# Decoder step: pooling layer and sliding-window attention layer, prompt and sample tokens

A Trainium2 kernel in Tile, and a series of changes to it. Each change is traced through the code, then its result is given.

The kernel runs six phases over three token chunks, each either a pooling layer (`phase_a`) or a sliding-window attention layer with sinks (`phase_b`), and each phase ends in `project` and a layer norm. Weights come from one flat list made by `build_stream`: `next_unit` hands them out by position, loads up to two units ahead into three `raw` slots, and splits each unit into high and low `F32R` halves for three-matmul products. The layer norm is the generator `ln_gen`, advanced by `tick` between the matmuls of the following phase, or by the closing `self.tick(100)` for the last one. Tiles come from tagged pools with fixed slot counts, and semaphores follow from the tracked reads and writes of each tile. A few buffers such as `tB`, `kT` and `V` exist once and are reused in place.

## The inputs

The reference program's inputs, by name, type and shape:

~~~text
x_prompt: float32 [1, 1024, 2048]
x_sample: float32 [8, 1, 2048]
state_pool: float32 [1, 8, 15, 2048]
cache_k: float32 [8, 128, 4, 64]
cache_v: float32 [8, 128, 4, 64]
w_in_a: float32 [1, 2048, 4096]
w_grp_a: float32 [1, 4, 512, 512]
scale_a: float32 [1, 2048]
w_out_a: float32 [1, 2048, 2048]
w_kv: float32 [2048, 512]
w_in_b: float32 [1, 2048, 4096]
sinks_b: float32 [1, 32]
w_out_b: float32 [1, 2048, 2048]
ln_g: float32 [2, 2048]
ln_b: float32 [2, 2048]
~~~

## The kernel

This version passes the check below.

~~~python
from contextlib import ExitStack
import numpy as np
import concourse.bass as bass
import concourse.tile as tile
from concourse import mybir
from concourse._compat import with_exitstack
F32 = mybir.dt.float32
F32R = mybir.dt.float32r
I32 = mybir.dt.int32
AF = mybir.ActivationFunctionType
ALU = mybir.AluOpType
AX = mybir.AxisListType
P = 128
D = 2048
NK = D // P
SEQ = 1024
NDEC = 8
PAST = 8192
WINDOWS = (2, 4, 8, 16)
NST = 15
NH = 32
NKV = 4
HD = 64
ALPHA = 4 ** 0.25
EPS = 1e-5
NEG = -1e30
TMAX = 384
CHUNKS = ((0, 384, 384), (3, 384, 384), (6, 256, 264))
PHASES = (("a", 0), ("a", 1), ("b", 0), ("a", 2), ("b", 1), ("b", 2))
C_SCALE, C_GA, C_BA, C_GB, C_BB, C_SINK, C_SDEC = 0, 16, 32, 48, 64, 80, 112
N_PRM = 116
K_ID, K_MC, K_MP, K_J, K_RC = 0, 128, 256, 384, 512
N_CST = 512 + 4 * NST
class Kern:
    def __init__(self, ctx, tc, io):
        self.tc, self.nc, self.io = tc, tc.nc, io
        nc = tc.nc
        pool = lambda name, **kw: ctx.enter_context(tc.tile_pool(name=name, **kw))
        self.one = pool("one", bufs=1)
        self.rawp = pool("rawp", bufs=3)
        self.wp = pool("wp", bufs=4)
        self.actp = pool("actp", bufs=66)
        self.ep = pool("ep", bufs=6)
        self.fp = pool("fp", bufs=6)
        self.lnp = pool("lnp", bufs=5)
        self.khp = pool("khp", bufs=1)
        self.smp = pool("smp", bufs=2)
        self.dram = pool("dram", bufs=1, space=bass.MemoryType.DRAM)
        self.psd = pool("psd", bufs=3, space=bass.MemoryType.PSUM)
        self.pss = pool("pss", bufs=1, space=bass.MemoryType.PSUM)
        self.pso = pool("pso", bufs=2, space=bass.MemoryType.PSUM)
        one = self.one
        self.prm = one.tile([P, N_PRM], F32, name="prm")
        self.cst = one.tile([P, N_CST], F32, name="cst")
        self.mki = one.tile([P, P], I32, name="mki")
        self.nsink = one.tile([P, NH], F32, name="nsink")
        self.carry = one.tile([P, NK, NST], F32, name="carry")
        self.kT = one.tile([P, 2, P + TMAX], F32, name="kT")
        self.V = one.tile([P, 4, 256], F32, name="V")
        self.rtab = one.tile([P, 2, TMAX], F32, name="rtab")
        self.tB = one.tile([P, TMAX], F32, name="tB")
        self.ln = None
        self.hd = [None] * 3
        self.n = 0
    def nm(self, s):
        self.n += 1
        return f"{s}_{self.n}"
    def act(self, dt):
        return self.actp.tile([P, TMAX], dt, tag="act", name=self.nm("act"))
    def f(self):
        return self.fp.tile([P, NST + TMAX], F32, tag="f", name=self.nm("f"))
    def psO(self):
        return self.pso.tile([P, 512], F32, tag="O", name=self.nm("pO"))
    def build_stream(self):
        io = self.io
        w = []
        for kind, _ in PHASES:
            if kind == "a":
                for g in range(4):
                    w += [io["wia"][4 * g + i] for i in range(4)]
                    w += [io["wia"][16 + 4 * g + i] for i in range(4)]
                    w.append(io["wg"][g])
                w += [io["woa"][m] for m in range(NK)]
            else:
                w += [io["wk"][0], io["wk"][1], io["wv"][0], io["wv"][1]]
                w += [io["wib"][0], io["wib"][1]]
                for t in range(16):
                    w.append(io["wib"][16 + t])
                    if t < 14:
                        w.append(io["wib"][t + 2])
                w += [io["wob"][m] for m in range(NK)]
        self.units = w
        self.raws, self.splits, self.pos = {}, {}, 0
    def raw_tile(self):
        return self.rawp.tile([P, D], F32, tag="raw", name=self.nm("raw"))
    def w_dma(self, i):
        if i < len(self.units) and i not in self.raws:
            r = self.raw_tile()
            if i == 0:
                for h in range(2):
                    s = slice(h * 1024, (h + 1) * 1024)
                    self.nc.sync.dma_start(r[:, s], self.units[i][:, s])
            else:
                self.nc.sync.dma_start(r[:], self.units[i])
            self.raws[i] = r
    def w_split(self, i):
        if i < len(self.units) and i not in self.splits:
            nc = self.nc
            r = self.raws[i]
            out = []
            for h in range(2):
                s = slice(h * 1024, (h + 1) * 1024)
                hi = self.wp.tile([P, 1024], F32R, tag="wh", name=self.nm("wh"))
                lo = self.wp.tile([P, 1024], F32R, tag="wl", name=self.nm("wl"))
                nc.scalar.copy(hi[:], r[:, s])
                nc.vector.tensor_sub(lo[:], r[:, s], hi[:].bitcast(F32))
                out.append((hi, lo))
            self.splits[i] = out
    def next_unit(self):
        i = self.pos
        self.pos += 1
        self.w_dma(i)
        self.w_dma(i + 1)
        self.w_split(i)
        self.w_dma(i + 2)
        self.w_split(i + 1)
        return self.splits[i]
    def dense(self, ps, unit, koff, mov, T):
        nc = self.nc
        n = len(mov)
        for k, (xh, xl) in enumerate(mov):
            kk = koff + k
            wh, wl = unit[kk // 8]
            s = slice((kk % 8) * P, (kk % 8 + 1) * P)
            nc.tensor.matmul(ps[:, :T], wh[:, s], xh, start=(k == 0), stop=False)
            nc.tensor.matmul(ps[:, :T], wh[:, s], xl, start=False, stop=False)
            nc.tensor.matmul(ps[:, :T], wl[:, s], xh, start=False, stop=(k == n - 1))
    def dense_x(self, T):
        unit = self.next_unit()
        ps = self.psd.tile([P, 512], F32, tag="D", name=self.nm("pD"))
        self.dense(ps, unit, 0, [(h[:, :T], l[:, :T]) for h, l in self.x], T)
        self.tick(2)
        return ps
    def tick(self, n):
        if self.ln is not None:
            for _ in range(n):
                if next(self.ln, 1):
                    self.ln = None
                    break
    def split(self, hi, lo, src):
        self.nc.scalar.copy(hi, src)
        self.nc.vector.tensor_sub(lo, src, hi.bitcast(F32))
    def x_dma(self, src, j, T):
        r = self.raw_tile()
        v = r[:, : 4 * T].rearrange("p (k t) -> p k t", k=4)
        self.nc.sync.dma_start(v, src[:, 4 * j : 4 * j + 4, :])
        return v
    def x_split(self, v, j, T, gate=None):
        for i in range(4):
            hi, lo = self.act(F32R), self.act(F32R)
            ins = self.nc.scalar.copy(hi[:, :T], v[:, i, :])
            self.nc.vector.tensor_sub(lo[:, :T], v[:, i, :], hi[:, :T].bitcast(F32))
            if gate is not None:
                self.tc.add_manual_dep(
                    ins.ins,
                    gate.ins.name,
                    mybir.DependencyInfo(mybir.DependencyClass.Sync, mybir.DependencyReason.DATA),
                    reason="slot order",
                )
            self.xnew.append((hi, lo))
    def ln_gen(self, pre, acc, T, gc, bc, out):
        nc = self.nc
        J = self.cst[:, K_J : K_J + P]
        lt = lambda: self.lnp.tile([P, TMAX], F32, tag="ln", name=self.nm("ln"))
        ps = self.psO()
        nc.tensor.matmul(ps[:, :T], J, acc[:, :T], start=True, stop=True)
        mu = lt()
        nc.scalar.copy(mu[:, :T], ps[:, :T])
        yield 0
        acc2 = lt()
        for m in range(NK):
            nc.vector.tensor_sub(pre[m][:, :T], pre[m][:, :T], mu[:, :T])
            if m == 0:
                nc.scalar.activation(acc2[:, :T], pre[m][:, :T], AF.Square)
            else:
                sq = lt()
                nc.scalar.activation(sq[:, :T], pre[m][:, :T], AF.Square)
                nc.gpsimd.tensor_add(acc2[:, :T], acc2[:, :T], sq[:, :T])
            yield 0
        ps = self.psO()
        nc.tensor.matmul(ps[:, :T], J, acc2[:, :T], start=True, stop=True)
        v, r, q = lt(), lt(), lt()
        nc.vector.tensor_scalar(v[:, :T], ps[:, :T], EPS, None, op0=ALU.add)
        nc.scalar.activation(r[:, :T], v[:, :T], AF.Sqrt)
        nc.vector.reciprocal(r[:, :T], r[:, :T])
        nc.vector.tensor_mul(q[:, :T], r[:, :T], r[:, :T])
        nc.vector.tensor_mul(q[:, :T], q[:, :T], v[:, :T])
        nc.vector.tensor_scalar(q[:, :T], q[:, :T], -0.5, 1.5, op0=ALU.mult, op1=ALU.add)
        nc.vector.tensor_mul(r[:, :T], r[:, :T], q[:, :T])
        yield 0
        for m in range(NK):
            nc.vector.tensor_mul(pre[m][:, :T], pre[m][:, :T], r[:, :T])
            nc.scalar.activation(
                pre[m][:, :T],
                pre[m][:, :T],
                AF.Identity,
                bias=self.prm[:, bc + m : bc + m + 1],
                scale=self.prm[:, gc + m : gc + m + 1],
            )
            nc.sync.dma_start(out[:, m, :], pre[m][:, :T])
            yield 0
    def project(self, G, T, nxt):
        nc = self.nc
        pre, acc = [], None
        self.xnew = []
        mov = [(h[:, :T], l[:, :T]) for h, l in G]
        held = {}
        for m in range(NK):
            unit = self.next_unit()
            if nxt is not None:
                src, Tn = nxt
                if m in (6, 13):
                    held[m] = self.x_dma(src, len(held), Tn)
            ps = self.psd.tile([P, 512], F32, tag="D", name=self.nm("pD"))
            self.dense(ps, unit, 0, mov, T)
            self.tick(2)
            xh, xl = self.x[m]
            pm = self.act(F32)
            nc.vector.scalar_tensor_tensor(
                pm[:, :T], xh[:, :T].bitcast(F32), ALPHA, ps[:, :T], op0=ALU.mult, op1=ALU.add
            )
            gate = nc.vector.scalar_tensor_tensor(
                pm[:, :T], xl[:, :T].bitcast(F32), ALPHA, pm[:, :T], op0=ALU.mult, op1=ALU.add
            )
            pre.append(pm)
            if m == 1:
                acc = self.lnp.tile([P, TMAX], F32, tag="ln", name=self.nm("ln"))
                nc.gpsimd.tensor_add(acc[:, :T], pre[0][:, :T], pm[:, :T])
            elif m > 1:
                nc.gpsimd.tensor_add(acc[:, :T], acc[:, :T], pm[:, :T])
            if nxt is not None:
                if m == 7:
                    self.x_split(held[6], 0, Tn, gate)
                elif m == 14:
                    self.x_split(held[13], 1, Tn, gate)
                elif m == 15:
                    for j in (2, 3):
                        self.x_split(self.x_dma(src, j, Tn), j, Tn, gate)
        self.x = self.xnew
        return pre, acc
    def phase_a(self, c):
        nc, io = self.nc, self.io
        _, Tp, T = CHUNKS[c]
        prm, cst = self.prm, self.cst
        G = []
        for g, w in enumerate(WINDOWS):
            ext = None
            if T > Tp:
                ext = self.one.tile([P, 4, NDEC, 16], F32, tag="dk", name=self.nm("ext"))
                nc.sync.dma_start(ext[:], io["st"][:, 4 * g : 4 * g + 4])
            dd = []
            for i in range(4):
                m = 4 * g + i
                ps = self.dense_x(T)
                U = self.f()
                nc.gpsimd.tensor_copy(U[:, :NST], self.carry[:, m, :])
                nc.scalar.copy(U[:, NST : NST + Tp], ps[:, :Tp])
                nc.gpsimd.tensor_copy(self.carry[:, m, :], U[:, Tp : Tp + NST])
                if ext is not None:
                    nc.vector.tensor_copy(ext[:, i, :, 15], ps[:, Tp:T])
                s = self.f()
                src, step = U, 1
                while step < w:
                    lo = NST - w + 2 * step
                    nc.vector.tensor_add(
                        s[:, lo : NST + Tp], src[:, lo : NST + Tp], src[:, lo - step : NST + Tp - step]
                    ) if src is U else None
                    if src is not U:
                        s2 = self.f()
                        nc.vector.tensor_add(
                            s2[:, lo : NST + Tp], src[:, lo : NST + Tp], src[:, lo - step : NST + Tp - step]
                        )
                        s = s2
                    src = s
                    step *= 2
                if c == 0:
                    o = K_RC + g * NST
                    nc.vector.tensor_mul(
                        s[:, NST : NST + w - 1], s[:, NST : NST + w - 1], cst[:, o : o + w - 1]
                    )
                nc.vector.scalar_tensor_tensor(
                    s[:, NST : NST + Tp], s[:, NST : NST + Tp], 1.0 / w, U[:, NST : NST + Tp],
                    op0=ALU.mult, op1=ALU.subtract,
                )
                if ext is not None:
                    sd = self.smp.tile([P, NDEC], F32, tag="sd", name=self.nm("sd"))
                    nc.vector.tensor_reduce(sd[:], ext[:, i, :, 16 - w : 16], axis=AX.X, op=ALU.add)
                    nc.vector.scalar_tensor_tensor(
                        s[:, NST + Tp : NST + T], sd[:], 1.0 / w, ext[:, i, :, 15],
                        op0=ALU.mult, op1=ALU.subtract,
                    )
                d = self.ep.tile([P, 2, TMAX], F32R, tag="e", name=self.nm("d"))
                self.split(d[:, 0, :T], d[:, 1, :T], s[:, NST : NST + T])
                dd.append((d[:, 0, :T], d[:, 1, :T]))
            if ext is not None:
                nc.sync.dma_start(io["nps"][:, 4 * g : 4 * g + 4], ext[:])
            sgs = []
            for i in range(4):
                if i % 2 == 0:
                    sg2 = self.ep.tile([P, 2, TMAX], F32, tag="e", name=self.nm("sg"))
                ps = self.dense_x(T)
                nc.scalar.activation(sg2[:, i % 2, :T], ps[:, :T], AF.Silu)
                sgs.append(sg2[:, i % 2, :T])
            unit = self.next_unit()
            for j in range(4):
                m = 4 * g + j
                ps = self.psd.tile([P, 512], F32, tag="D", name=self.nm("pD"))
                self.dense(ps, unit, 4 * j, dd, T)
                gf = self.f()
                nc.vector.scalar_tensor_tensor(
                    gf[:, :T], ps[:, :T], prm[:, C_SCALE + m : C_SCALE + m + 1], sgs[j],
                    op0=ALU.mult, op1=ALU.mult,
                )
                gh, gl = self.act(F32R), self.act(F32R)
                self.split(gh[:, :T], gl[:, :T], gf[:, :T])
                G.append((gh, gl))
        if T > Tp:
            nc.sync.dma_start(io["npp"], self.carry[:])
        return G
    def rope(self, ps, T, out):
        nc = self.nc
        qf = self.f()
        nc.scalar.copy(qf[:, :T], ps[:, :T])
        for h in range(2):
            for a in range(2):
                i0, o0 = h * 64 + a * 32, h * 64 + 32 - a * 32
                nc.gpsimd.tensor_mul(
                    self.tB[o0 : o0 + 8, :T], qf[i0 : i0 + 8, :T], self.rtab[i0 : i0 + 8, 1, :T]
                )
        nc.vector.tensor_mul(out, ps[:, :T], self.rtab[:, 0, :T])
        nc.vector.tensor_add(out, out, self.tB[:, :T])
    def kv_proj(self, c):
        nc, io = self.nc, self.io
        _, Tp, T = CHUNKS[c]
        nb = Tp // P
        if c == 0:
            nc.gpsimd.memset(self.kT[:, :, 0:P], 0.0)
            nc.gpsimd.memset(self.V[:, 0, :], 0.0)
        else:
            nc.gpsimd.tensor_copy(self.kT[:, :, 0:P], self.kT[:, :, TMAX : TMAX + P])
            nc.gpsimd.tensor_copy(self.V[:, 0, :], self.V[:, 3, :])
        nc.sync.dma_start(self.rtab[:, :, :T], io[f"rt{c}"])
        dec = T > Tp
        if dec:
            self.kdec = self.one.tile([P, 2, NDEC], F32, tag="kdec", name="kdec")
        for pr in range(2):
            ps = self.dense_x(T)
            if dec:
                kf = self.f()
                self.rope(ps, T, kf[:, :T])
                nc.gpsimd.tensor_copy(self.kT[:, pr, P : P + Tp], kf[:, :Tp])
                nc.gpsimd.tensor_copy(self.kdec[:, pr, :], kf[:, Tp:T])
            else:
                self.rope(ps, T, self.kT[:, pr, P : P + Tp])
        ps = self.pss.tile([P, 3, 512], F32, tag="S", name=self.nm("pS"))
        starts = [b * P for b in range(nb)] + ([T - P] if dec else [])
        for u in range(2):
            unit = self.next_unit()
            for k in range(8):
                xh, xl = self.x[u * 8 + k]
                wh, wl = unit[k // 4]
                s = slice((k % 4) * 256, (k % 4 + 1) * 256)
                first, last = u == 0 and k == 0, u == 1 and k == 7
                for b, t0 in enumerate(starts):
                    o = ps[:, b, :256]
                    nc.tensor.matmul(o, xh[:, t0 : t0 + P], wh[:, s], start=first, stop=False)
                    nc.tensor.matmul(o, xl[:, t0 : t0 + P], wh[:, s], start=False, stop=False)
                    nc.tensor.matmul(o, xh[:, t0 : t0 + P], wl[:, s], start=False, stop=last)
            self.tick(2)
        nc.vector.tensor_copy(self.V[:, 1 : 1 + nb, :], ps[:, :nb, :256])
        if dec:
            self.vd = self.one.tile([P, 256], F32, tag="vd", name="vd")
            nc.scalar.copy(self.vd[96:P, :], ps[96:P, 2, :256])
            nc.sync.dma_start(io["nkp"], self.kT[:, :, nb * P : (nb + 1) * P])
            nc.sync.dma_start(io["nvp"], self.V[:, nb, :])
    def dec_pair(self, pr):
        nc, io = self.nc, self.io
        dk = self.one.tile([P, NDEC, P], F32, tag="dk", name=self.nm("dk"))
        dv = self.one.tile([P, NDEC, P], F32, tag="dv", name=self.nm("dv"))
        nc.sync.dma_start(dk[:], io["ck"][pr])
        nc.sync.dma_start(dv[:], io["cv"][pr])
        nc.gpsimd.tensor_copy(dk[:, :, P - 1], self.kdec[:, pr, :])
        for b in range(NDEC):
            nc.sync.dma_start(
                dv[P - 1 : P, b, :], self.vd[P - NDEC + b : P - NDEC + b + 1, pr * P : (pr + 1) * P]
            )
        nc.sync.dma_start(io["nks"][pr], dk[:])
        nc.sync.dma_start(io["nvs"][pr], dv[:])
        return dk, dv
    def kv_stack(self, kv, Tp):
        nc = self.nc
        r = (kv % 2) * 64
        n = P + Tp
        KH = self.khp.tile([P, P + TMAX], F32R, tag="kh", name=self.nm("kh"))
        KL = self.khp.tile([P, P + TMAX], F32R, tag="kl", name=self.nm("kl"))
        src = self.kT[r : r + 64, kv // 2, :n]
        for h in (r, 64 - r):
            nc.scalar.copy(KH[h : h + 64, :n], src)
        for h in (r, 64 - r):
            nc.vector.tensor_sub(KL[h : h + 64, :n], src, KH[r : r + 64, :n].bitcast(F32))
        return KH, KL
    def q_tile(self, t, c):
        nc = self.nc
        _, Tp, T = CHUNKS[c]
        ps = self.dense_x(T)
        q = self.f()
        self.rope(ps, T, q[:, :T])
        qs = self.ep.tile([P, 2, TMAX], F32R, tag="e", name=self.nm("qs"))
        nc.scalar.copy(qs[0:64, 0, :Tp], q[0:64, :Tp])
        nc.scalar.copy(qs[64:P, 1, :Tp], q[64:P, :Tp])
        nc.vector.tensor_sub(qs[64:P, 0, :Tp], q[0:64, :Tp], qs[0:64, 0, :Tp].bitcast(F32))
        nc.vector.tensor_sub(qs[0:64, 1, :Tp], q[64:P, :Tp], qs[64:P, 1, :Tp].bitcast(F32))
        if T > Tp:
            kv = t // 4
            r = (kv % 2) * 64
            if t % 4 == 0:
                self.qd[kv] = self.smp.tile([P, NDEC, 8], F32, tag="qd", name=self.nm("qd"))
            for j in range(2):
                nc.vector.tensor_copy(
                    self.qd[kv][r : r + 64, :, 2 * (t % 4) + j], q[64 * j : 64 * j + 64, Tp:T]
                )
        return qs
    def softmax(self, t, c, qs):
        nc = self.nc
        _, Tp, T = CHUNKS[c]
        nb = Tp // P
        KH, KL = self.kst
        ps = self.pss.tile([P, 3, 512], F32, tag="S", name=self.nm("pS"))
        for b in range(nb):
            for j in range(2):
                o = ps[:, b, j * 256 : j * 256 + 256]
                lh = qs[:, j, b * P : (b + 1) * P]
                nc.tensor.matmul(o, lh, KH[:, b * P : b * P + 256], start=True, stop=False)
                nc.tensor.matmul(o, lh, KL[:, b * P : b * P + 256], start=False, stop=True)
        sc = self.ep.tile([P, 2 * TMAX], F32, tag="e", name=self.nm("sc"))
        n2 = 2 * nb
        s4 = sc[:, : n2 * P].rearrange("p (b j k) -> p b j k", b=nb, j=2)
        s3 = sc[:, : n2 * P].rearrange("p (i k) -> p i k", k=P)
        p4 = ps[:, :nb, :].rearrange("p b (j k) -> p b j k", j=2)
        b0 = 0
        if c == 0:
            nc.gpsimd.memset(s3[:, 0:2, :], NEG)
            b0 = 1
        nc.scalar.copy(s4[:, b0:], p4[:, b0:, :, 0:P])
        nc.vector.copy_predicated(
            s4, self.mki[:, None, None, :].to_broadcast([P, nb, 2, P]), p4[:, :, :, P : 2 * P]
        )
        sm = lambda: self.smp.tile([P, 6], F32, tag="sm", bufs=10, name=self.nm("sm"))
        mx, nm, es, rs = sm(), sm(), sm(), sm()
        nc.vector.tensor_reduce(mx[:, :n2], s3, axis=AX.X, op=ALU.max)
        v3 = lambda a: a[:, :n2].rearrange("p (b j) -> p b j", j=2)
        nsk = self.nsink[:, None, 2 * t : 2 * t + 2].to_broadcast([P, nb, 2])
        nc.vector.scalar_tensor_tensor(v3(nm), v3(mx), -0.125, nsk, op0=ALU.mult, op1=ALU.min)
        nc.vector.tensor_tensor(v3(es), v3(nm), nsk, op=ALU.subtract)
        nc.scalar.activation(es[:, :n2], es[:, :n2], AF.Exp)
        for i in range(n2):
            nc.scalar.activation(
                s3[:, i, :], s3[:, i, :], AF.Exp, bias=nm[:, i : i + 1], scale=0.125,
                accum_out=rs[:, i : i + 1],
            )
        nc.vector.tensor_add(rs[:, :n2], rs[:, :n2], es[:, :n2])
        nc.vector.reciprocal(rs[:, :n2], rs[:, :n2])
        nc.vector.tensor_mul(s3, s3, rs[:, :n2, None].to_broadcast([P, n2, P]))
        return sc
    def gate_tile(self, t, c):
        nc = self.nc
        _, Tp, T = CHUNKS[c]
        ps = self.dense_x(T)
        th = self.f()
        nc.scalar.activation(th[:, :T], ps[:, :T], AF.Tanh, scale=0.5)
        nc.vector.scalar_tensor_tensor(
            th[:, :T], th[:, :T], 1.0, ps[:, :T], op0=ALU.add, op1=ALU.mult
        )
        if T > Tp:
            kv = t // 4
            if t % 4 == 0:
                self.sgd[kv] = self.smp.tile([P, 4, NDEC], F32, tag="sgd", name=self.nm("sgd"))
            nc.gpsimd.tensor_copy(self.sgd[kv][:, t % 4, :], th[:, Tp:T])
        return th
    def attend(self, t, c, sc, sg):
        nc = self.nc
        _, Tp, T = CHUNKS[c]
        nb = Tp // P
        kv = t // 4
        cst = self.cst
        mc = cst[:, None, K_MC : K_MC + P].to_broadcast([P, nb, P])
        mp = cst[:, None, K_MP : K_MP + P].to_broadcast([P, nb, P])
        PC = self.ep.tile([P, 2, TMAX], F32, tag="e", name=self.nm("pc"))
        PP = self.ep.tile([P, 2, TMAX], F32, tag="e", name=self.nm("pp"))
        for j in range(2):
            pt = self.psO()
            for b in range(nb):
                i = 2 * b + j
                nc.tensor.transpose(
                    pt[:, b * P : (b + 1) * P], sc[:, i * P : (i + 1) * P], cst[:, K_ID : K_ID + P]
                )
            p3 = pt[:, :Tp].rearrange("p (b k) -> p b k", k=P)
            nc.vector.tensor_mul(PC[:, j, :Tp].rearrange("p (b k) -> p b k", k=P), p3, mc)
            nc.vector.tensor_mul(PP[:, j, :Tp].rearrange("p (b k) -> p b k", k=P), p3, mp)
        o = self.psO()
        vs = slice(kv * HD, (kv + 1) * HD)
        for b in range(nb):
            bs = slice(b * P, (b + 1) * P)
            prev = not (c == 0 and b == 0)
            for j in range(2):
                nc.tensor.matmul(
                    o[64 * j : 64 * j + 64, bs], self.V[:, b + 1, vs], PC[:, j, bs], start=True, stop=not prev
                )
            if prev:
                for j in range(2):
                    nc.tensor.matmul(
                        o[64 * j : 64 * j + 64, bs], self.V[:, b, vs], PP[:, j, bs], start=False, stop=True
                    )
        a = self.f()
        nc.vector.scalar_tensor_tensor(
            a[:, :Tp], o[:, :Tp], 0.5, sg[:, :Tp], op0=ALU.mult, op1=ALU.mult
        )
        ah, al = self.act(F32R), self.act(F32R)
        self.split(ah[:, :Tp], al[:, :Tp], a[:, :Tp])
        self.A.append((ah, al))
        if T > Tp and t % 4 == 3:
            self.decode(kv, Tp, T)
    def decode(self, kv, Tp, T):
        nc = self.nc
        r = (kv % 2) * 64
        dk, dv = self.dkv
        qd, sgd = self.qd[kv], self.sgd[kv]
        ident = self.cst[:, K_ID : K_ID + P]
        w = lambda: self.smp.tile([P, P], F32, tag="dw", name=self.nm("dw"))
        ps = self.psO()
        for b in range(NDEC):
            nc.tensor.matmul(
                ps[:, 8 * b : 8 * b + 8], dk[r : r + 64, b, :], qd[r : r + 64, b, :], start=True, stop=True
            )
        st = w()
        nc.vector.tensor_copy(st[:, :64], ps[:, :64])
        ps = self.psO()
        nc.tensor.transpose(ps[:64, :P], st[:, :64], ident)
        s = w()
        nc.vector.tensor_copy(s[:64, :], ps[:64, :P])
        sm = lambda: self.smp.tile([P, 1], F32, tag="s1", bufs=6, name=self.nm("s1"))
        mx, es, rs = sm(), sm(), sm()
        sk = self.prm[:64, C_SDEC + kv : C_SDEC + kv + 1]
        nc.vector.tensor_reduce(mx[:64], s[:64, :], axis=AX.X, op=ALU.max)
        nc.vector.scalar_tensor_tensor(mx[:64], mx[:64], 0.125, sk, op0=ALU.mult, op1=ALU.max)
        nc.vector.tensor_sub(es[:64], sk, mx[:64])
        nc.vector.tensor_scalar(mx[:64], mx[:64], -1.0, None, op0=ALU.mult)
        nc.scalar.activation(es[:64], es[:64], AF.Exp)
        nc.scalar.activation(s[:64, :], s[:64, :], AF.Exp, bias=mx[:64], scale=0.125, accum_out=rs[:64])
        nc.vector.tensor_add(rs[:64], rs[:64], es[:64])
        nc.vector.reciprocal(rs[:64], rs[:64])
        nc.vector.tensor_scalar(s[:64, :], s[:64, :], rs[:64], None, op0=ALU.mult)
        ps = self.psO()
        nc.tensor.transpose(ps[:, :64], s[:64, :], ident[:64, :64])
        pd = w()
        nc.vector.tensor_copy(
            pd[:, :64].rearrange("p (b j t) -> p b j t", b=NDEC, j=2),
            ps[:, :64].rearrange("p (b t j) -> p b j t", b=NDEC, j=2),
        )
        po = self.psO()
        for b in range(NDEC):
            for j in range(2):
                nc.tensor.matmul(
                    po[64 * j : 64 * j + 64, 4 * b : 4 * b + 4],
                    dv[:, b, r : r + 64],
                    pd[:, 8 * b + 4 * j : 8 * b + 4 * j + 4],
                    start=True,
                    stop=True,
                )
        a = w()
        a3 = a[:, :32].rearrange("p (t b) -> p t b", t=4)
        nc.vector.scalar_tensor_tensor(
            a3, po[:, :32].rearrange("p (b t) -> p t b", t=4), 0.5, sgd[:], op0=ALU.mult, op1=ALU.mult
        )
        for i in range(4):
            ah, al = self.A[4 * kv + i]
            self.split(ah[:, Tp:T], al[:, Tp:T], a3[:, i, :])
    def phase_b(self, c):
        _, Tp, T = CHUNKS[c]
        self.A, self.qd, self.sgd = [], {}, {}
        self.kv_proj(c)
        qs = {0: self.q_tile(0, c)}
        wait = None
        for t in range(16):
            if t % 4 == 0:
                self.kst = self.kv_stack(t // 4, Tp)
            if CHUNKS[c][2] > Tp and t % 8 == 2:
                self.dkv = self.dec_pair(t // 8)
            if t < 15:
                qs[t + 1] = self.q_tile(t + 1, c)
            if wait is not None:
                self.attend(*wait)
            sc = self.softmax(t, c, qs.pop(t))
            sg = self.gate_tile(t, c)
            wait = (t, c, sc, sg)
        self.attend(*wait)
        return self.A
    def run(self):
        nc, io = self.nc, self.io
        self.build_stream()
        self.w_dma(0)
        T0 = CHUNKS[0][2]
        self.xnew = []
        xs = [self.x_dma(io["x0"], 0, T0), self.x_dma(io["x0"], 1, T0)]
        nc.sync.dma_start(self.prm[:], io["prm"])
        nc.sync.dma_start(self.cst[:], io["cst"])
        nc.sync.dma_start(self.mki[:], io["mki"])
        self.w_split(0)
        for j in range(4):
            if j >= 2:
                xs.append(self.x_dma(io["x0"], j, T0))
            self.x_split(xs[j], j, T0)
        self.x = self.xnew
        nc.gpsimd.memset(self.carry[:], 0.0)
        nc.gpsimd.memset(self.tB[:], 0.0)
        nc.vector.tensor_scalar(
            self.nsink[:], self.prm[:, C_SINK : C_SINK + NH], -1.0, None, op0=ALU.mult
        )
        for i, (kind, c) in enumerate(PHASES):
            T = CHUNKS[c][2]
            G = self.phase_a(c) if kind == "a" else self.phase_b(c)
            self.tick(100)
            nxt = None
            if i + 1 < len(PHASES):
                nk, ncx = PHASES[i + 1]
                nxt = (io[f"x{ncx}"] if nk == "a" else self.hd[ncx], CHUNKS[ncx][2])
            pre, acc = self.project(G, T, nxt)
            if kind == "a":
                self.hd[c] = self.dram.tile([P, NK, T], F32, tag=f"h{c}", name=f"h{c}")
                self.ln = self.ln_gen(pre, acc, T, C_GA, C_BA, self.hd[c])
            else:
                self.ln = self.ln_gen(pre, acc, T, C_GB, C_BB, io[f"y{c}"])
        self.tick(100)
@with_exitstack
def tile_decoder_step(ctx: ExitStack, tc: tile.TileContext, io: dict):
    Kern(ctx, tc, io).run()
_PERM = np.concatenate([np.arange(0, 8), np.arange(16, 40), np.arange(8, 16), np.arange(40, 64)])
def _m_tiles(w):
    k, m = w.shape
    return np.ascontiguousarray(
        w.reshape(k // P, P, m // P, P).transpose(2, 1, 0, 3).reshape(m // P, P, -1)
    )
def _head_perm(n):
    return (np.arange(n)[:, None] * HD + _PERM[None, :]).reshape(-1)
def _cols(v):
    return v.reshape(NK, P).T
def _rope_tables():
    f = np.float32
    inv = (f(500000.0) ** (-np.arange(0, 16, 2, dtype=f) / f(16))).astype(f)
    out = []
    for b0, Tp, T in CHUNKS:
        pos = np.concatenate([np.arange(b0 * P, b0 * P + Tp), np.full(T - Tp, PAST)]).astype(f)
        ang = (pos[None, :] * inv[:, None]).astype(f)
        c, s = np.cos(ang).astype(f), np.sin(ang).astype(f)
        tab = np.zeros((P, 2, T), f)
        tab[:, 0, :] = 1.0
        for h in (0, 64):
            tab[h : h + 8, 0] = c
            tab[h + 32 : h + 40, 0] = c
            tab[h : h + 8, 1] = s
            tab[h + 32 : h + 40, 1] = -s
        out.append(tab)
    return out
def _consts():
    f = np.float32
    cst = np.zeros((P, N_CST), f)
    i = np.arange(P)
    cst[:, K_ID : K_ID + P] = np.eye(P, dtype=f)
    cst[:, K_MC : K_MC + P] = i[:, None] <= i[None, :]
    cst[:, K_MP : K_MP + P] = i[:, None] > i[None, :]
    cst[:, K_J : K_J + P] = 1.0 / D
    for g, w in enumerate(WINDOWS):
        cst[:, K_RC + g * NST : K_RC + (g + 1) * NST] = w / np.minimum(w, np.arange(NST) + 1.0)
    return cst, (i[None, :] <= i[:, None]).astype(np.int32)
def kernel(**inputs):
    import concourse.bacc as _bacc
    from concourse.bass_utils import run_bass_kernel_spmd as _run
    x = {n: np.asarray(v) for n, v in inputs.items()}
    arrays = {}
    xp, xs = x["x_prompt"][0], x["x_sample"][:, 0]
    for c, (b0, Tp, T) in enumerate(CHUNKS):
        t = xp[b0 * P : b0 * P + Tp]
        if T > Tp:
            t = np.concatenate([t, xs], axis=0)
        arrays[f"x{c}"] = t.reshape(T, NK, P).transpose(2, 1, 0)
    arrays["wia"] = _m_tiles(x["w_in_a"][0])
    arrays["wg"] = (
        x["w_grp_a"][0].reshape(4, 4, P, 4, P).transpose(0, 2, 3, 1, 4).reshape(4, P, D)
    )
    arrays["woa"] = _m_tiles(x["w_out_a"][0])
    wkv = x["w_kv"]
    arrays["wk"] = _m_tiles(wkv[:, :256][:, _head_perm(NKV)])
    arrays["wv"] = wkv[:, 256:].reshape(2, 8, P, 256).transpose(0, 2, 1, 3).reshape(2, P, D)
    wib = x["w_in_b"][0]
    arrays["wib"] = _m_tiles(np.concatenate([wib[:, :D][:, _head_perm(NH)], wib[:, D:]], axis=1))
    arrays["wob"] = _m_tiles(x["w_out_b"][0])
    st = np.zeros((P, NK, NDEC, 16), np.float32)
    st[..., :NST] = x["state_pool"][0].reshape(NDEC, NST, NK, P).transpose(3, 2, 0, 1)
    arrays["st"] = st
    ck = x["cache_k"][:, :, :, _PERM]
    k = np.zeros((2, P, NDEC, P), np.float32)
    k[..., : P - 1] = ck[:, 1:].reshape(NDEC, P - 1, 2, P).transpose(2, 3, 0, 1)
    arrays["ck"] = k
    v = np.zeros((2, P, NDEC, P), np.float32)
    v[:, : P - 1] = x["cache_v"][:, 1:].reshape(NDEC, P - 1, 2, P).transpose(2, 1, 0, 3)
    arrays["cv"] = v
    prm = np.zeros((P, N_PRM), np.float32)
    prm[:, C_SCALE : C_SCALE + 16] = _cols(x["scale_a"][0])
    prm[:, C_GA : C_GA + 16] = _cols(x["ln_g"][0])
    prm[:, C_BA : C_BA + 16] = _cols(x["ln_b"][0])
    prm[:, C_GB : C_GB + 16] = _cols(x["ln_g"][1])
    prm[:, C_BB : C_BB + 16] = _cols(x["ln_b"][1])
    sinks = x["sinks_b"][0]
    prm[:, C_SINK : C_SINK + NH] = sinks[None, :]
    prm[:64, C_SDEC : C_SDEC + NKV] = np.tile(sinks.reshape(NKV, 8).T, (NDEC, 1))
    arrays["prm"] = prm
    arrays["cst"], arrays["mki"] = _consts()
    for c, tab in enumerate(_rope_tables()):
        arrays[f"rt{c}"] = tab
    arrays = {n: np.ascontiguousarray(a) for n, a in arrays.items()}
    outs = {f"y{c}": (P, NK, T) for c, (_, _, T) in enumerate(CHUNKS)}
    outs.update(
        npp=(P, NK, NST), nps=(P, NK, NDEC, 16), nkp=(P, 2, P), nvp=(P, 256),
        nks=(2, P, NDEC, P), nvs=(2, P, NDEC, P),
    )
    nc = _bacc.Bacc("TRN2", target_bir_lowering=False, num_devices=1, dynamic_dma_scratch_size=1024)
    io = {}
    for n, a in arrays.items():
        io[n] = nc.dram_tensor(f"in_{n}", a.shape, mybir.dt.from_np(a.dtype), kind="ExternalInput").ap()
    for n, s in outs.items():
        io[n] = nc.dram_tensor(f"out_{n}", s, F32, kind="ExternalOutput").ap()
    with tile.TileContext(nc) as tc:
        tile_decoder_step(tc, io)
    r = _run(nc, [{f"in_{n}": a for n, a in arrays.items()}], core_ids=[0])
    o = {n: np.asarray(r.results[0][f"out_{n}"]) for n in outs}
    tok = [o[f"y{c}"].transpose(2, 1, 0).reshape(-1, D) for c in range(3)]
    y = np.concatenate(tok, axis=0)
    y_prompt = np.ascontiguousarray(y[:SEQ])[None]
    y_sample = np.ascontiguousarray(y[SEQ:])[:, None]
    npp = np.ascontiguousarray(o["npp"].transpose(2, 1, 0).reshape(NST, D))[None, None]
    nps = np.ascontiguousarray(o["nps"][..., 1:].transpose(2, 3, 1, 0).reshape(NDEC, NST, D))[None]
    inv = np.argsort(_PERM)
    nkp = o["nkp"].transpose(2, 1, 0).reshape(P, NKV, HD)[:, :, inv][None]
    nvp = o["nvp"].reshape(P, NKV, HD)[None]
    nks = o["nks"].transpose(2, 3, 0, 1).reshape(NDEC, P, NKV, HD)[..., inv]
    nvs = o["nvs"].transpose(2, 1, 0, 3).reshape(NDEC, P, NKV, HD)
    c = np.ascontiguousarray
    return y_prompt, y_sample, npp, nps, c(nkp), c(nvp), c(nks), c(nvs)
~~~

## The check

Each version is built for the chip and then run in the instruction-level simulator with its race detector on. The run must end, and the outputs must be finite and agree with the reference within bounds. A version can fail by a data race (a PSUM bank conflict among them), a semaphore race, a deadlock, NaN or inf, wrong values, a read of memory that it has not written, or a refusal by the build. The simulator fills memory that was never written with NaN and refuses most reads of bytes that still belong to an earlier tile. Tile gives a tile its slot at its first write; tiles of one tag take their slots in the order in which the code first writes them, while other ready work may be reordered; a deadlock over slots is found when the kernel is built.

## Change 1, to the kernel above

~~~diff
--- before.py
+++ after.py
@@ -82,8 +82,8 @@
                     w.append(io["wg"][g])
                 w += [io["woa"][m] for m in range(NK)]
             else:
-                w += [io["wk"][0], io["wk"][1], io["wv"][0], io["wv"][1]]
-                w += [io["wib"][0], io["wib"][1]]
+                w += [io["wk"][0], io["wk"][1], io["wib"][0]]
+                w += [io["wv"][0], io["wv"][1], io["wib"][1]]
                 for t in range(16):
                     w.append(io["wib"][16 + t])
                     if t < 14:
@@ -338,7 +338,8 @@
                     self.tB[o0 : o0 + 8, :T], qf[i0 : i0 + 8, :T], self.rtab[i0 : i0 + 8, 1, :T]
                 )
         nc.vector.tensor_mul(out, ps[:, :T], self.rtab[:, 0, :T])
-        nc.vector.tensor_add(out, out, self.tB[:, :T])
+    def rope_end(self, T, out):
+        self.nc.vector.tensor_add(out, out, self.tB[:, :T])
     def kv_proj(self, c):
         nc, io = self.nc, self.io
         _, Tp, T = CHUNKS[c]
@@ -358,10 +359,13 @@
             if dec:
                 kf = self.f()
                 self.rope(ps, T, kf[:, :T])
+                self.rope_end(T, kf[:, :T])
                 nc.gpsimd.tensor_copy(self.kT[:, pr, P : P + Tp], kf[:, :Tp])
                 nc.gpsimd.tensor_copy(self.kdec[:, pr, :], kf[:, Tp:T])
             else:
                 self.rope(ps, T, self.kT[:, pr, P : P + Tp])
+                self.rope_end(T, self.kT[:, pr, P : P + Tp])
+        q0 = self.q_tile(0, c)
         ps = self.pss.tile([P, 3, 512], F32, tag="S", name=self.nm("pS"))
         starts = [b * P for b in range(nb)] + ([T - P] if dec else [])
         for u in range(2):
@@ -383,6 +387,7 @@
             nc.scalar.copy(self.vd[96:P, :], ps[96:P, 2, :256])
             nc.sync.dma_start(io["nkp"], self.kT[:, :, nb * P : (nb + 1) * P])
             nc.sync.dma_start(io["nvp"], self.V[:, nb, :])
+        return q0
     def dec_pair(self, pr):
         nc, io = self.nc, self.io
         dk = self.one.tile([P, NDEC, P], F32, tag="dk", name=self.nm("dk"))
@@ -415,6 +420,11 @@
         ps = self.dense_x(T)
         q = self.f()
         self.rope(ps, T, q[:, :T])
+        return q
+    def q_stack(self, t, c, q):
+        nc = self.nc
+        _, Tp, T = CHUNKS[c]
+        self.rope_end(T, q[:, :T])
         qs = self.ep.tile([P, 2, TMAX], F32R, tag="e", name=self.nm("qs"))
         nc.scalar.copy(qs[0:64, 0, :Tp], q[0:64, :Tp])
         nc.scalar.copy(qs[64:P, 1, :Tp], q[64:P, :Tp])
@@ -487,11 +497,10 @@
                 self.sgd[kv] = self.smp.tile([P, 4, NDEC], F32, tag="sgd", name=self.nm("sgd"))
             nc.gpsimd.tensor_copy(self.sgd[kv][:, t % 4, :], th[:, Tp:T])
         return th
-    def attend(self, t, c, sc, sg):
+    def transpose(self, c, sc):
         nc = self.nc
         _, Tp, T = CHUNKS[c]
         nb = Tp // P
-        kv = t // 4
         cst = self.cst
         mc = cst[:, None, K_MC : K_MC + P].to_broadcast([P, nb, P])
         mp = cst[:, None, K_MP : K_MP + P].to_broadcast([P, nb, P])
@@ -507,6 +516,12 @@
             p3 = pt[:, :Tp].rearrange("p (b k) -> p b k", k=P)
             nc.vector.tensor_mul(PC[:, j, :Tp].rearrange("p (b k) -> p b k", k=P), p3, mc)
             nc.vector.tensor_mul(PP[:, j, :Tp].rearrange("p (b k) -> p b k", k=P), p3, mp)
+        return PC, PP
+    def attend(self, t, c, PC, PP, sg):
+        nc = self.nc
+        _, Tp, T = CHUNKS[c]
+        nb = Tp // P
+        kv = t // 4
         o = self.psO()
         vs = slice(kv * HD, (kv + 1) * HD)
         for b in range(nb):
@@ -588,22 +603,28 @@
     def phase_b(self, c):
         _, Tp, T = CHUNKS[c]
         self.A, self.qd, self.sgd = [], {}, {}
-        self.kv_proj(c)
-        qs = {0: self.q_tile(0, c)}
-        wait = None
+        q = [self.kv_proj(c)]
+        qs = self.q_stack(0, c, q[0])
+        q.append(self.q_tile(1, c))
+        sc = sg = None
         for t in range(16):
             if t % 4 == 0:
                 self.kst = self.kv_stack(t // 4, Tp)
-            if CHUNKS[c][2] > Tp and t % 8 == 2:
+            if T > Tp and t % 8 == 2:
                 self.dkv = self.dec_pair(t // 8)
+            if t >= 1:
+                pt = self.transpose(c, sc)
+            sc = self.softmax(t, c, qs)
+            sg1 = self.gate_tile(t, c)
             if t < 15:
-                qs[t + 1] = self.q_tile(t + 1, c)
-            if wait is not None:
-                self.attend(*wait)
-            sc = self.softmax(t, c, qs.pop(t))
-            sg = self.gate_tile(t, c)
-            wait = (t, c, sc, sg)
-        self.attend(*wait)
+                qs = self.q_stack(t + 1, c, q[t + 1])
+            if t >= 1:
+                self.attend(t - 1, c, *pt, sg)
+            sg = sg1
+            if t < 14:
+                q.append(self.q_tile(t + 2, c))
+        pt = self.transpose(c, sc)
+        self.attend(15, c, *pt, sg)
         return self.A
     def run(self):
         nc, io = self.nc, self.io
~~~

The change splits `rope`, `q_tile` and `attend` into earlier and later parts, moves the first `q_tile` into `kv_proj`, and reorders the weight stream and the loop in `phase_b`. Two things are to be checked: whether `tB` still holds the values of a given `rope` when its own `rope_end` reads them, and whether the order of units in `build_stream` equals the order of the `next_unit` calls.

`rope` writes `self.tB` with four `nc.gpsimd.tensor_mul` calls, and `rope_end` reads it in one `tensor_add`. In `kv_proj` each of the two key tiles calls `rope` and then `rope_end`, on either branch. `q0 = self.q_tile(0, c)` then calls `rope`, and the value matmuls after it do not touch `tB`. `phase_b` calls `q_stack(0, ...)` before `q_tile(1, c)`, and trip `t` calls `q_stack` for `t + 1` before `q_tile(t + 2, c)`. The 18 `rope` and 18 `rope_end` calls of a phase alternate strictly. The tracked dependencies on `tB` put each write after the preceding read, so every `rope_end` adds its own products.

The list holds two `wk` units, `wib[0]`, two `wv` units, `wib[1]`, then `wib[16 + t]` followed by `wib[t + 2]` while `t < 14`, then 16 `wob` units. The calls come from the `pr` loop, `q_tile(0)`, the `u` loop, `q_tile(1)`, then `gate_tile(t)` followed by `q_tile(t + 2)`, then `project`. Both sequences have 52 entries and agree at every position.

Verdict: it passes the check.

Result: the version passed the check.

## Change 2, on top of change 1

~~~diff
--- before.py
+++ after.py
@@ -168,7 +168,7 @@
                     reason="slot order",
                 )
             self.xnew.append((hi, lo))
-    def ln_gen(self, pre, acc, T, gc, bc, out):
+    def ln_gen(self, pre, acc, T, gc, bc, out, last):
         nc = self.nc
         J = self.cst[:, K_J : K_J + P]
         lt = lambda: self.lnp.tile([P, TMAX], F32, tag="ln", name=self.nm("ln"))
@@ -380,7 +380,6 @@
                     nc.tensor.matmul(o, xh[:, t0 : t0 + P], wh[:, s], start=first, stop=False)
                     nc.tensor.matmul(o, xl[:, t0 : t0 + P], wh[:, s], start=False, stop=False)
                     nc.tensor.matmul(o, xh[:, t0 : t0 + P], wl[:, s], start=False, stop=last)
-            self.tick(2)
         nc.vector.tensor_copy(self.V[:, 1 : 1 + nb, :], ps[:, :nb, :256])
         if dec:
             self.vd = self.one.tile([P, 256], F32, tag="vd", name="vd")
@@ -543,8 +542,6 @@
         ah, al = self.act(F32R), self.act(F32R)
         self.split(ah[:, :Tp], al[:, :Tp], a[:, :Tp])
         self.A.append((ah, al))
-        if T > Tp and t % 4 == 3:
-            self.decode(kv, Tp, T)
     def decode(self, kv, Tp, T):
         nc = self.nc
         r = (kv % 2) * 64
@@ -575,6 +572,7 @@
         nc.vector.tensor_add(rs[:64], rs[:64], es[:64])
         nc.vector.reciprocal(rs[:64], rs[:64])
         nc.vector.tensor_scalar(s[:64, :], s[:64, :], rs[:64], None, op0=ALU.mult)
+        yield
         ps = self.psO()
         nc.tensor.transpose(ps[:, :64], s[:64, :], ident[:64, :64])
         pd = w()
@@ -606,7 +604,7 @@
         q = [self.kv_proj(c)]
         qs = self.q_stack(0, c, q[0])
         q.append(self.q_tile(1, c))
-        sc = sg = None
+        sc = sg = dec = None
         for t in range(16):
             if t % 4 == 0:
                 self.kst = self.kv_stack(t // 4, Tp)
@@ -620,27 +618,57 @@
                 qs = self.q_stack(t + 1, c, q[t + 1])
             if t >= 1:
                 self.attend(t - 1, c, *pt, sg)
+            if dec is not None:
+                next(dec, None)
+                dec = None
+            if T > Tp and t % 4 == 3:
+                dec = self.decode(t // 4, Tp, T)
+                next(dec)
             sg = sg1
             if t < 14:
                 q.append(self.q_tile(t + 2, c))
         pt = self.transpose(c, sc)
         self.attend(15, c, *pt, sg)
+        if dec is not None:
+            next(dec, None)
         return self.A
+    def start(self):
+        nc, io = self.nc, self.io
+        T = CHUNKS[0][2]
+        for i in range(2):
+            self.raws[i] = self.raw_tile()
+            self.splits[i] = [
+                tuple(
+                    self.wp.tile([P, 1024], F32R, tag=tg, name=self.nm(tg)) for tg in ("wh", "wl")
+                )
+                for _ in range(2)
+            ]
+        self.xnew, xs = [], []
+        quarter = lambda q: slice(q * 512, (q + 1) * 512)
+        for q in range(4):
+            nc.sync.dma_start(self.raws[0][:, quarter(q)], self.units[0][:, quarter(q)])
+            for k in (4 * q, 4 * q + 2):
+                r = self.ep.tile([P, 2, TMAX], F32, tag="e", name=self.nm("x0"))
+                nc.sync.dma_start(r[:, :, :T], io["x0"][:, k : k + 2, :])
+                xs.append(r)
+            nc.sync.dma_start(self.raws[1][:, quarter(q)], self.units[1][:, quarter(q)])
+        nc.sync.dma_start(self.prm[:], io["prm"])
+        nc.sync.dma_start(self.cst[:], io["cst"])
+        nc.sync.dma_start(self.mki[:], io["mki"])
+        for q in range(4):
+            for i in range(2):
+                hi, lo = self.splits[i][q // 2]
+                o = slice((q % 2) * 512, (q % 2 + 1) * 512)
+                self.split(hi[:, o], lo[:, o], self.raws[i][:, quarter(q)])
+                if i == 0:
+                    for j in range(4):
+                        hi, lo = self.act(F32R), self.act(F32R)
+                        self.split(hi[:, :T], lo[:, :T], xs[2 * q + j // 2][:, j % 2, :T])
+                        self.xnew.append((hi, lo))
     def run(self):
         nc, io = self.nc, self.io
         self.build_stream()
-        self.w_dma(0)
-        T0 = CHUNKS[0][2]
-        self.xnew = []
-        xs = [self.x_dma(io["x0"], 0, T0), self.x_dma(io["x0"], 1, T0)]
-        nc.sync.dma_start(self.prm[:], io["prm"])
-        nc.sync.dma_start(self.cst[:], io["cst"])
-        nc.sync.dma_start(self.mki[:], io["mki"])
-        self.w_split(0)
-        for j in range(4):
-            if j >= 2:
-                xs.append(self.x_dma(io["x0"], j, T0))
-            self.x_split(xs[j], j, T0)
+        self.start()
         self.x = self.xnew
         nc.gpsimd.memset(self.carry[:], 0.0)
         nc.gpsimd.memset(self.tB[:], 0.0)
@@ -658,9 +686,9 @@
             pre, acc = self.project(G, T, nxt)
             if kind == "a":
                 self.hd[c] = self.dram.tile([P, NK, T], F32, tag=f"h{c}", name=f"h{c}")
-                self.ln = self.ln_gen(pre, acc, T, C_GA, C_BA, self.hd[c])
+                self.ln = self.ln_gen(pre, acc, T, C_GA, C_BA, self.hd[c], False)
             else:
-                self.ln = self.ln_gen(pre, acc, T, C_GB, C_BB, io[f"y{c}"])
+                self.ln = self.ln_gen(pre, acc, T, C_GB, C_BB, io[f"y{c}"], i + 1 == len(PHASES))
         self.tick(100)
 @with_exitstack
 def tile_decoder_step(ctx: ExitStack, tc: tile.TileContext, io: dict):
~~~

The change makes `decode` a two-step generator driven from `phase_b`, replaces the initial loads with `start`, drops a `tick` in `kv_proj`, and passes an unused `last` to `ln_gen`. Two things are to be checked: whether the eight `x0` tiles can pass through the six `ep` slots without a circular wait, and whether each `decode` step runs after its `qd`, `sgd` and `A` entries are complete.

`start` loads eight `x0` tiles of tag `e` from the sync queue into six slots. The seventh and eighth loads, made at `q` 3, need the slots of `xs[0]` and `xs[1]`. Those are freed by the splits of `q` 0 with `i` 0, which read `xs[0]`, `xs[1]` and quarter 0 of `raws[0]`; all three loads stand ahead on the queue. The splits write 32 of 66 `act` slots and the four `wh` and four `wl` slots, all unused so far. Nothing behind the waiting loads is needed to free the slots, so no circle closes.

`decode(kv)` starts at trip `4*kv + 3`. Its last `qd` columns come from `q_stack` at trip `4*kv + 2`, its last `sgd` entry from `gate_tile` earlier in trip `4*kv + 3`, and `self.dkv` was set at trip 2 or 10. The second step runs at trip `4*kv + 4` after `attend(t - 1, ...)`, or after `self.attend(15, ...)` for `kv` 3, so `A[4*kv + 3]` exists. Between the steps only `s` of the two `dw` slots must survive, and no other `decode` starts.

The dropped `tick` is covered by the 34 `dense_x` calls of the phase, which make 68 ticks for the 34 yields of `ln_gen`. The yields are used up before `attend(9)`, the first call to need an `act` slot of the old `pre`.

Verdict: it passes the check.

Result: the version passed the check.

## Change 3, on top of change 2

~~~diff
--- before.py
+++ after.py
@@ -177,26 +177,36 @@
         mu = lt()
         nc.scalar.copy(mu[:, :T], ps[:, :T])
         yield 0
-        acc2 = lt()
+        ps = self.psO()
+        acc2 = None
         for m in range(NK):
-            nc.vector.tensor_sub(pre[m][:, :T], pre[m][:, :T], mu[:, :T])
-            if m == 0:
-                nc.scalar.activation(acc2[:, :T], pre[m][:, :T], AF.Square)
+            eng = nc.gpsimd if last and m % 4 == 3 else nc.vector
+            eng.tensor_sub(pre[m][:, :T], pre[m][:, :T], mu[:, :T])
+            sq = lt()
+            if last and m % 4 == 1:
+                nc.vector.tensor_mul(sq[:, :T], pre[m][:, :T], pre[m][:, :T])
             else:
-                sq = lt()
                 nc.scalar.activation(sq[:, :T], pre[m][:, :T], AF.Square)
+            if last:
+                nc.tensor.matmul(ps[:, :T], J, sq[:, :T], start=(m == 0), stop=(m == NK - 1))
+            elif m == 0:
+                acc2 = sq
+            else:
                 nc.gpsimd.tensor_add(acc2[:, :T], acc2[:, :T], sq[:, :T])
             yield 0
-        ps = self.psO()
-        nc.tensor.matmul(ps[:, :T], J, acc2[:, :T], start=True, stop=True)
+        if not last:
+            nc.tensor.matmul(ps[:, :T], J, acc2[:, :T], start=True, stop=True)
         v, r, q = lt(), lt(), lt()
         nc.vector.tensor_scalar(v[:, :T], ps[:, :T], EPS, None, op0=ALU.add)
         nc.scalar.activation(r[:, :T], v[:, :T], AF.Sqrt)
         nc.vector.reciprocal(r[:, :T], r[:, :T])
         nc.vector.tensor_mul(q[:, :T], r[:, :T], r[:, :T])
-        nc.vector.tensor_mul(q[:, :T], q[:, :T], v[:, :T])
-        nc.vector.tensor_scalar(q[:, :T], q[:, :T], -0.5, 1.5, op0=ALU.mult, op1=ALU.add)
-        nc.vector.tensor_mul(r[:, :T], r[:, :T], q[:, :T])
+        nc.vector.scalar_tensor_tensor(
+            q[:, :T], q[:, :T], -0.5, v[:, :T], op0=ALU.mult, op1=ALU.mult
+        )
+        nc.vector.scalar_tensor_tensor(
+            r[:, :T], q[:, :T], 1.5, r[:, :T], op0=ALU.add, op1=ALU.mult
+        )
         yield 0
         for m in range(NK):
             nc.vector.tensor_mul(pre[m][:, :T], pre[m][:, :T], r[:, :T])
~~~

The change makes the final `ln_gen` accumulate its squares in PSUM and spread work over more engines, and fuses the last three instructions of the reciprocal-root refinement into two for every call. Two things are to be checked: whether `ps`, requested before the loop, owns its `psO` slot from its first matmul until `v` is computed, and whether the fused instructions leave the same refined value in `r`.

`ps = self.psO()` is requested before the loop, but a tile gets its slot at its first write. With `last` false that write is the matmul on `acc2` after the loop, and the read into `v` follows with no `yield` between, so interleaved `psO` users take nothing from it. With `last` true the first write is the matmul at `m == 0`. This call runs wholly under the closing `self.tick(100)`, where 34 yields fit and no attention work draws on the two `O` slots. The tile is `[P, 512]` in F32, one full bank, so no other group's `start` lands there; the Trainium skill's PSUM page says such a matmul clears the written bits of the whole bank, in the quadrants it writes. One `start` and 15 adds of `J` times `sq` give the mean square that `acc2` gave. The GpSimd subtractions touch only SBUF.

The earlier refinement was `r * (1.5 - 0.5 * r * r * v)`. Now `q` is `r * r`, then `(q * -0.5) * v`, and `r` becomes `(q + 1.5) * r`. That is the same expression, and the in-place `r` is read and written element by element. `r` scales `pre[m]` as it did.

Verdict: it passes the check.

Result: the version passed the check.
